# A change to a kernel

A Trainium2 kernel in raw Bass. Each change is traced through the code before it is run; then its result is given, and at the end why.

## The inputs

From the reference program:

~~~python
D_MODEL = 1024
BATCH = 1
SEQ = 256
DEPTH = 2
BRANCH_W = 512
N_BRANCH = 3
CONV_K = 3
POOL_WINDOWS = (2, 4, 8, 16)
N_POOL_GROUPS = 4
POOL_GROUP_W = BRANCH_W // N_POOL_GROUPS
N_HEADS = 8
N_KV_HEADS = 2
HEAD_DIM = 64
KV_W = N_KV_HEADS * HEAD_DIM
WINDOW = 128
BLOCK = 128
ROPE_THETA = 10000.0
NEG_INF = -1e30
D_FF = 3584
N_EXPERTS = 8
TOP_K = 2
D_FF_EXPERT = 1792
PLE_DIM = 256
EPS = 1e-6
OFF_CONV_C = BRANCH_W
OFF_CONV_U = 2 * BRANCH_W
OFF_POOL = 3 * BRANCH_W
OFF_Q = OFF_POOL + BRANCH_W
OFF_K = OFF_Q + N_HEADS * HEAD_DIM
OFF_V = OFF_K + KV_W
OFF_GATE = OFF_V + KV_W
D_IN = OFF_GATE + N_BRANCH * D_MODEL
kernel_name = 'hybrid_conv_pool_swa_moe_trunk'
_drawn_inputs = setup_inputs
def setup_inputs(seed: int = 0) -> dict:
    key = jax.random.key(seed)
    ks = jax.random.split(key, 24)
    def nrm(k, shape, scale):
        return jax.random.normal(k, shape, jnp.float32) * scale
    def gain(k, shape):
        return 1.0 + 0.01 * jax.random.normal(k, shape, jnp.float32)
    n_dense = (DEPTH + 1) // 2
    n_moe = DEPTH // 2
    return {
        'x': nrm(ks[0], (BATCH, SEQ, D_MODEL), 1.0),
        'p': nrm(ks[1], (DEPTH, BATCH, SEQ, PLE_DIM), 1.0),
        'positions': jnp.broadcast_to(jnp.arange(SEQ, dtype=jnp.int32), (BATCH, SEQ)),
        'norm_mix_g': gain(ks[2], (DEPTH, D_MODEL)),
        'w_in': nrm(ks[3], (DEPTH, D_MODEL, D_IN), D_MODEL ** -0.5),
        'conv_w': nrm(ks[4], (DEPTH, CONV_K, BRANCH_W), CONV_K ** -0.5),
        'pool_w': nrm(ks[5], (DEPTH, N_POOL_GROUPS, POOL_GROUP_W, POOL_GROUP_W), POOL_GROUP_W ** -0.5),
        'pool_scale': 1.0 + 0.1 * jax.random.normal(ks[6], (DEPTH, BRANCH_W), jnp.float32),
        'attn_sinks': nrm(ks[7], (DEPTH, N_HEADS), 1.0),
        'w_branch': nrm(ks[8], (DEPTH, N_BRANCH, BRANCH_W, D_MODEL), BRANCH_W ** -0.5),
        'w_out': nrm(ks[9], (DEPTH, D_MODEL, D_MODEL), D_MODEL ** -0.5),
        'norm_ffn_g': gain(ks[10], (DEPTH, D_MODEL)),
        'ffn_w_gu': nrm(ks[11], (n_dense, D_MODEL, 2 * D_FF), D_MODEL ** -0.5),
        'ffn_w_down': nrm(ks[12], (n_dense, D_FF, D_MODEL), D_FF ** -0.5),
        'moe_router': nrm(ks[13], (n_moe, D_MODEL, N_EXPERTS), D_MODEL ** -0.5),
        'moe_w_gu': nrm(ks[14], (n_moe, N_EXPERTS, D_MODEL, 2 * D_FF_EXPERT), D_MODEL ** -0.5),
        'moe_w_down': nrm(ks[15], (n_moe, N_EXPERTS, D_FF_EXPERT, D_MODEL), D_FF_EXPERT ** -0.5),
        'norm_ple_g': gain(ks[16], (DEPTH, D_MODEL)),
        'ple_w_proj': nrm(ks[17], (DEPTH, PLE_DIM, D_MODEL), PLE_DIM ** -0.5),
        'ple_w_gate': nrm(ks[18], (DEPTH, D_MODEL, D_MODEL), D_MODEL ** -0.5),
        'final_norm_g': gain(ks[19], (D_MODEL,)),
    }
def setup_inputs(seed=0):
    import zlib
    import numpy as np
    out = dict(_drawn_inputs(seed))
    spreads = {}
    factors = {'norm_mix_g': 2.716,
     'attn_sinks': 19.205,
     'norm_ffn_g': 13.046,
     'norm_ple_g': 200.0,
     'final_norm_g': 182.558,
     'p': 3.937,
     'ple_w_proj': 3.944,
     'ple_w_gate': 5.795}
    for name, (base, spread) in spreads.items():
        noise = np.random.default_rng([zlib.crc32(name.encode()), seed]).standard_normal(out[name].shape)
        drawn = base * np.exp(spread * noise) if base else spread * noise
        out[name] = __import__('jax').numpy.asarray(drawn.astype(out[name].dtype))
    for name, factor in factors.items():
        out[name] = (out[name] * factor).astype(out[name].dtype)
    return out
~~~

## The kernel

This version passes the check below. Parts that the changes do not touch are left out, as marked.

~~~python
from contextlib import ExitStack
import numpy as np
import concourse.bass as bass
from concourse import mybir
F32 = mybir.dt.float32
F32R = mybir.dt.float32r
I32 = mybir.dt.int32
U32 = mybir.dt.uint32
ALU = mybir.AluOpType
ACT = mybir.ActivationFunctionType
AX = mybir.AxisListType
P = 128
D = 1024
SEQ = 256
NB = SEQ // P
KD = D // P
DEPTH = 2
BW = 512
CH = BW // P
# ... lines 20 to 22 left out
EXPERTS = 8
# ... lines 24 to 33 left out
CHAN_BANKS = (4, 5, 6, 7, 2, 3, 4, 5)
POOL_EVAC = 1
OUT_BANKS = (2, 0)
PROJ_BANKS = [(0, 2), (2, 0)]
SCATTER_BANKS = (2, 6)
LOGIT_BANKS = (6, 4)
T_CHAN = 3
PIECES = 4
T_GATE = T_CHAN + 8
T_OUT = T_GATE + 18
T_FFN = [T_OUT + 4, T_OUT + 5]
T_PROJ = [T_FFN[0] + 6 * (D_FF // 512), T_OUT + 4]
# ... lines 46 to 60 left out
EXPERT_TILES = (("gate", 0, 0), ("gate", 0, 1), ("up", 0, 0), ("up", 0, 1),
                ("gate", 1, 0), ("gate", 1, 1), ("up", 1, 0), ("up", 1, 1), ("down", 0, 0), ("down", 0, 1),
                ("gate", 2, 0), ("gate", 2, 1), ("up", 2, 0), ("up", 2, 1), ("down", 1, 0), ("down", 1, 1),
                ("both", 3, 0), ("both", 3, 1), ("down", 2, 0), ("down", 2, 1), ("down", 3, 0))
# ... lines 65 to 75 left out
def turn_bank(n, blk, half):
    if n == 7:
        return 4 + 2 * half + blk
    return (6 + blk, OUT_BANKS[blk])[half] if n == 2 else (6, 4)[half] + blk
def trunk(nc, x, p, positions, norm_mix_g, w_in, conv_w, pool_w, pool_scale, attn_sinks, w_branch,
# ... lines 81 to 83 left out
    with ctx:
        def sb(name, shape, dt=F32):
            return ctx.enter_context(nc.sbuf_tensor(name, shape, dt))
        def sem(name):
            return ctx.enter_context(nc.semaphore(name))
        raw = sb("raw", [P, RAW, TILE])
        split = sb("split", [P, SPLIT, 2, TILE], F32R)
        X = sb("X", [P, NB, D])
# ... lines 92 to 94 left out
        hT = sb("hT", [P, 2, KD, SEQ], F32R)
        br = sb("br", [P, 6, CH * SEQ], F32R)
# ... lines 97 to 104 left out
        prT = sb("prT", [P, 4, P])
# ... lines 106 to 115 left out
        ident = sb("ident", [P, P])
        below = sb("below", [P, P])
        ones = sb("ones", [P, P])
        slot_row = sb("slot_row", [P, P])
# ... lines 120 to 136 left out
        logit = sb("logit", [P, NB, EXPERTS])
        top = sb("top", [P, NB, 8])
        topi = sb("topi", [P, NB, 8], U32)
        topf = sb("topf", [P, NB, 8])
        hot = sb("hot", [P, NB, 2, EXPERTS])
        wts = sb("wts", [P, NB, 4])
        comb = sb("comb", [P, NB, 1])
        sel = sb("sel", [P, NB, EXPERTS])
# ... lines 145 to 147 left out
        more_i = sb("more_i", [P, 1], I32)
        G = sb("G", [P, NB, P], F32R)
        GT = sb("GT", [P, SEQ], F32R)
# ... lines 151 to 157 stand in the diff
        pick_w = sb("pick_w", [P, 2, NB, 2])
        y_rows = nc.dram_tensor("y_rows", [SEQ, D], F32, kind="Internal").ap()
        ye_rows = [None, nc.dram_tensor("ye_rows1", [(EXPERTS - 1) * P, D], F32, kind="Internal").ap(),
# ... lines 161 to 165 left out
        vpad = M[:, 0:2, :].rearrange("p b n -> p (b n)")[:, 0:CH * (SEQ + 2)].rearrange(
            "p (c n) -> p c n", c=CH)
        cacc = [M[:, 0:2, :].rearrange("p b n -> p (b n)")[:, 1536:2048].rearrange("p (c n) -> p c n", c=2),
# ... lines 169 to 174 stand in the diff
        aT_moe = hTf[:, 2 * D:2 * D + 1024].rearrange("p (s k n) -> p s k n", s=2, k=4)
        aT_tail = hTf[:, 3 * D:3 * D + 512].rearrange("p (s k n) -> p s k n", s=2, k=2)
        rows_in, rows_out = Y[:, 0, :], Y[:, 1, :]
        brf = br[:, :, :].rearrange("p r n -> p (r n)")
        spare = [qT[:, :, :].rearrange("p c n -> p (c n)"), kT[:, :, :, :].rearrange("p h s n -> p (h s n)")]
        aT_dense = brf[:, 0:4096].rearrange("p (u s k n) -> p u s k n", u=2, s=2, k=4)
        ps = ctx.enter_context(nc.psum_tensor("ps", [P, 8, 512], F32))
# ... lines 182 to 197 left out
        turned, hT_hi, hT_lo = sem("turned"), sem("hT_hi"), sem("hT_lo")
# ... lines 199 to 212 left out
        out_done, x_out = sem("out_done"), sem("x_out")
# ... lines 214 to 220 left out
        aT_lo = [sem(f"aT_lo{i}") for i in range(3)]
        x_ffn = sem("x_ffn")
        x_moe, x_more = sem("x_moe"), sem("x_more")
# ... lines 224 to 229 stand in the diff
        route_done = [None] + [sem(f"route_done{i}") for i in (1, 2)]
        slots_ready = [None] + [sem(f"slots_ready{i}") for i in (1, 2)]
        rows_landed = [None] + [sem(f"rows_landed{i}") for i in (1, 2)]
# ... lines 233 to 248 left out
        def buffer(t, s):
            at = t - LAYER_T0[1]
            if 0 <= at < EXTRA and at % (SPLIT + 1) == 0:
                return br[:, 2 * s:2 * s + 2, :].rearrange("p r n -> p (r n)")
# ... lines 253 to 265 left out
        def wait_half(eng, b, nh, signal, n0, t, i=0, per=0):
# ... lines 267 to 282 left out
        def _(sp):
# ... lines 284 to 316 left out
            for b in range(NB):
                sp.dma_start(X[:, b, :], x[0, b * P:(b + 1) * P, :]).then_inc(x_in[b], 16)
# ... lines 319 to 372 left out
        def _(pool):
            pool.memset(ones[:, :], 1.0).then_inc(consts, 1)
            pool.memset(power[:, :], -0.5).then_inc(consts, 1)
            pool.memset(ident[:, :], 0.0).then_inc(cstep, 1)
            pool.memset(below[:, :], 1.0).then_inc(cstep, 1)
# ... lines 378 to 391 left out
            pool.affine_select(out=mask[:, :], in_=mask[:, :], compare_op=ALU.is_gt, fill=NEG,
                               base=0, pattern=[[1, SEQ]], channel_multiplier=-1).then_inc(cstep, 1)
            pool.wait_ge(cstep, 4)
            pool.affine_select(out=mask[:, :], in_=mask[:, :], compare_op=ALU.is_ge, fill=NEG,
                               base=P, pattern=[[-1, SEQ]], channel_multiplier=1).then_inc(consts, 1)
# ... lines 397 to 412 left out
            def rms(n):
                for b in range(NB):
                    pool.wait_ge(ms_ready, 2 * (NB * n + b + 1))
                    if n == 0:
                        pool.tensor_scalar(rstd[:, b:b + 1], ms[:, b, 0:1], EPS, None, ALU.add).then_inc(ms_plus, 1)
# ... lines 418 to 436 left out
            def chain(ins):
                done[0] += 1
                ins.then_inc(pool_step, 1)
                pool.wait_ge(pool_step, done[0])
# ... lines 441 to 489 left out
            for l in range(DEPTH):
                for n in range(3):
                    if l and n == 2:
                        pool.wait_ge(y_stored, 16 * NB)
                        pool.wait_ge(turned, 28)
# ... lines 495 to 509 left out
        def _(act):
            def split_hi(t, i=0, per=0, stream=1):
# ... lines 512 to 516 left out
                act.activation(buffer(t, 0), raw[:, t % RAW, :], ACT.Copy).then_inc(hi, 1)
            def turn_hi(n, places=None):
                for at, (b, half) in enumerate(turn_order(n)):
                    if places is None or at in places:
                        act.wait_ge(turned, 4 * n + at + 1)
# ... lines 522 to 527 stand in the diff
                                         scale=g_col[:, 2 * i + k:2 * i + k + 1])
                ins.then_inc(signal, 1)
            def split_gate_hi(i):
# ... lines 531 to 536 left out
            def mean_square(b, nh, ready, count, into=None):
                act.wait_ge(ready, count)
                act.activation(Y[:, b, cols(nh)] if into is None else into, X[:, b, cols(nh)], ACT.Square, scale=D ** -0.5,
                               accum_out=ms[:, b, nh:nh + 1]).then_inc(ms_ready, 1)
            def weight_exp():
                act.wait_ge(sel_ready, 3)
# ... lines 543 to 546 left out
            def store_y(b):
                act.wait_ge(y_ready, 2 * (NB * 4 + b + 1))
                act.dma_start(y_rows[b * P:(b + 1) * P, :], Y[:, b, :]).then_inc(y_stored, 16)
# ... lines 550 to 589 left out
            def expert(s, t0, i, last):
                used = STREAMS[s][3]
                for j in range(BODY_TILES):
# ... lines 593 to 608 left out
                    if j == AT_LAST:
                        act.wait_ge(a_turned[s], LAST_F + 1 + i * (LAST_F + 1))
                        act.activation(aT_tail[:, 0], ps[:, 7, 0:SEQ].rearrange("p (k n) -> p k n", k=2),
                                       ACT.Copy).then_inc(aT_hi[s], 1)
                        if not last:
                            gather_hi(s, 1, 2 + i * 2)
                    if last and s == 1 and j == AT_SILU[1]:
                        act.wait_ge(gT_turned, 1)
                        act.activation(GT[:, :], ps[:, 7, 0:SEQ], ACT.Copy).then_inc(gT_ready, 1)
                for nh in range(2):
# ... lines 619 to 622 left out
                    if last and s == 1:
                        act.activation(ye[:, 0, cols(nh)], ps[:, nh, :], ACT.Copy).then_inc(ye_hi, 1)
                    else:
                        act.wait_ge(rows_free[s], 1 + i)
                        act.activation(rows_out[:, cols(nh)], ps[:, nh, :], ACT.Copy).then_inc(down_free[s], 1)
# ... lines 628 to 669 left out
            for l in range(DEPTH):
# ... lines 671 to 680 left out
                for b in range(NB):
                    wait_product(act, b, NB - 1, kv_done, l + 1, t0 + 2)
                    act.activation(v_sb[:, b, :], ps[:, 2 + b, P:2 * P], ACT.Copy).then_inc(v_ready, 1)
# ... lines 684 to 705 left out
                for c in range(6):
                    for step in range(3):
# ... lines 708 to 718 left out
                        if at == 17:
                            turn_hi(4 * l + 1, (0, 1))
# ... lines 721 to 728 left out
                        if at == ATT_OUT:
                            act.wait_ge(att_done, l + 1)
                            for h in range(2):
                                act.activation(brv[:, 4, 2 * h:2 * h + 2, :],
                                               ps[:, 2 + h, :].rearrange("p (c n) -> p c n", c=2), ACT.Copy
                                               ).then_inc(att_hi, 1)
                if l == 0:
                    act.wait_ge(router_lo, 1)
                    act.activation(router_split[:, :, 0], router_sb[:, :, :], ACT.Copy).then_inc(router_hi, 1)
                split_hi(t0 + T_OUT + 2)
                turn_hi(4 * l + 1, (2, 3))
                split_hi(t0 + T_OUT + 3)
                for nh in range(2):
                    mean_square(0, nh, x_out, 4 * l + nh + 1)
# ... lines 743 to 759 stand in the diff
                u = t0 + T_PLE[l]
                if l:
# ... lines 762 to 769 left out
                if l == 0:
                    for nh in range(2):
                        mean_square(1, nh, x_ffn, nh + 3)
# ... lines 773 to 775 left out
                turn_hi(4 * l + 3, (0, 1))
# ... lines 777 to 780 left out
                turn_hi(4 * l + 3, (2, 3))
# ... lines 782 to 817 left out
        def _(dve):
            done = [0]
            def chain(ins):
                done[0] += 1
                ins.then_inc(dve_step, 1)
                dve.wait_ge(dve_step, done[0])
# ... lines 824 to 828 left out
            def gate_lo(t, signal, i):
                for k in range(2):
                    ins = dve.scalar_tensor_tensor(out=slot(t, 1, D)[:, k, :], in0=raw_slot(t, D)[:, k, :],
                                                   scalar=g_col[:, 2 * i + k:2 * i + k + 1],
                                                   in1=slot(t, 0, D)[:, k, :].bitcast(F32),
                                                   op0=ALU.mult, op1=ALU.subtract)
# ... lines 835 to 839 left out
            def norm(n, b):
                dve.wait_ge(g_in, 16 * n)
                dve.wait_ge(rstd_ready, NB * n + b + 1)
                for nh in range(2):
                    dve.scalar_tensor_tensor(out=Y[:, b, cols(nh)], in0=X[:, b, cols(nh)],
                                             scalar=rstd[:, b:b + 1], in1=g_row[:, cols(nh)],
                                             op0=ALU.mult, op1=ALU.mult).then_inc(y_ready, 1)
            def turn_lo(n, places=None):
                for at, (b, half) in enumerate(turn_order(n)):
                    if places is None or at in places:
                        dve.wait_ge(hT_hi, 4 * n + at + 1)
                        ks = slice(4 * half, 4 * half + 4)
                        dve.tensor_tensor(hT[:, 1, ks, b * P:(b + 1) * P],
# ... lines 853 to 858 stand in the diff
                                  pT[:, 0].bitcast(F32), ALU.subtract).then_inc(pT_lo, 1)
            def add_half_to_x(b, nh, bank, signal):
                dve.tensor_tensor(X[:, b, cols(nh)], ps[:, bank, :], X[:, b, cols(nh)], ALU.add
                                  ).then_inc(signal, 1)
            def rotate(src, dst, nh, b, nth):
# ... lines 864 to 869 left out
                for s in range(2):
                    cosb = cos1[:, b, :].unsqueeze(1).broadcast_to([P, nh, HALF])
                    sinb = sin2[:, b, s, :].unsqueeze(1).broadcast_to([P, nh, HALF])
# ... lines 873 to 875 left out
                for d in dst:
                    ins = dve.tensor_tensor(d, t1.rearrange("p h s d -> p h (s d)"),
                                            t2.rearrange("p h s d -> p h (s d)"), ALU.add)
# ... lines 879 to 883 left out
            def mask_scores(l, u):
# ... lines 885 to 892 left out
                for h in range(nh):
                    ins = dve.scalar_tensor_tensor(out=s3[:, h, :], in0=ps[:, 6, h * n:(h + 1) * n],
                                                   scalar=HD ** -0.5, in1=mask[:, SEQ - n:SEQ],
                                                   op0=ALU.mult, op1=ALU.add)
                chain(ins)
                chain(dve.tensor_reduce(mx[:, 0:nh], s3, AX.X, ALU.max))
                chain(dve.tensor_tensor(mx[:, 0:nh], mx[:, 0:nh], sinks_sb[:, h0:h0 + nh], ALU.max))
                dve.tensor_scalar(nmx[:, u % 2, 0:nh], mx[:, 0:nh], -1.0, None, ALU.mult)
                dve.tensor_tensor(esk[:, u % 2, 0:nh], sinks_sb[:, h0:h0 + nh], mx[:, 0:nh], ALU.subtract
                                  ).then_inc(masked, 1)
            def scale_probs(l, u):
                nh = 4 if u < 2 else 2
                dve.wait_ge(exped, 6 * l + u + 1)
                chain(dve.tensor_tensor(rden[:, 0:nh], den[:, u % 2, 0:nh], esk[:, u % 2, 0:nh], ALU.add))
# ... lines 907 to 911 left out
            def build_g():
                for b in range(NB):
                    ins = dve.tensor_scalar(G[:, b, :], slot_row[:, :], rank[:, b:b + 1], None, ALU.is_equal)
                ins.then_inc(g_ready, 1)
# ... lines 916 to 924 stand in the diff
                dve.wait_ge(xe_hi[s], n + half + 1)
                ks = slice(4 * half, 4 * half + 4)
                dve.tensor_tensor(xe[:, 1, ks, :], ps[:, 2 + half, :].rearrange("p (k n) -> p k n", k=4),
                                  xe[:, 0, ks, :].bitcast(F32), ALU.subtract).then_inc(xe_lo[s], 1)
            def dense(t0):
                for j in range(DENSE_N):
                    for f in range(DENSE_F):
# ... lines 932 to 937 left out
                        if j == turn_tile(f) + 1:
                            for b in range(NB):
                                dve.wait_ge(aT_hi[0], NB * f + b + 1)
                                dve.tensor_tensor(aT_dense[:, f % 2, 1, :, tokens(b)],
                                                  ps[:, 6 + b, :].rearrange("p (k n) -> p k n", k=4),
                                                  aT_dense[:, f % 2, 0, :, tokens(b)].bitcast(F32), ALU.subtract
# ... lines 944 to 952 left out
            def add_pick(s, n):
                b, k = n // 2, n % 2
                dve.wait_ge(picks_in[n % 2], 16 * (2 * (s - 1) + n // 2 + 1))
                dve.scalar_tensor_tensor(out=X[:, b, :], in0=Y[:, n % 2, :],
                                         scalar=pick_w[:, s - 1, b, k:k + 1], in1=X[:, b, :],
                                         op0=ALU.mult, op1=ALU.add).then_inc(picks_used, 1)
                dve.wait_ge(picks_used, 4 * (s - 1) + n + 1)
            def expert(s, t0, i, last):
                used = STREAMS[s][3]
                for j in range(BODY_TILES):
# ... lines 963 to 976 left out
                    if j in AT_EVICT:
                        dve.wait_ge(aT_hi[s], AT_EVICT.index(j) + 1 + i * (LAST_F + 1))
                        dve.tensor_tensor(aT_moe[:, 1], ps[:, 6, :].rearrange("p (k n) -> p k n", k=4),
                                          aT_moe[:, 0].bitcast(F32), ALU.subtract).then_inc(aT_lo[s], 1)
# ... lines 981 to 990 left out
                    if j == AT_LAST:
                        dve.wait_ge(aT_hi[s], LAST_F + 1 + i * (LAST_F + 1))
                        dve.tensor_tensor(aT_tail[:, 1], ps[:, 7, 0:SEQ].rearrange("p (k n) -> p k n", k=2),
                                          aT_tail[:, 0].bitcast(F32), ALU.subtract).then_inc(aT_lo[s], 1)
# ... lines 995 to 998 left out
                if last and s == 1:
                    for nh in range(2):
                        dve.wait_ge(ye_hi, nh + 1)
                        dve.tensor_tensor(ye[:, 1, cols(nh)], ps[:, nh, :], ye[:, 0, cols(nh)].bitcast(F32),
                                          ALU.subtract).then_inc(ye_lo, 1)
            def token_weights():
# ... lines 1005 to 1009 left out
                for b in range(NB):
                    chain(dve.tensor_scalar(comb[:, b, 0:1], hot[:, b, 0, last:], wts[:, b, 2:3], None, ALU.mult))
                    chain(dve.scalar_tensor_tensor(out=comb[:, b, 0:1], in0=hot[:, b, 1, last:],
                                                   scalar=wts[:, b, 3:4], in1=comb[:, b, 0:1],
                                                   op0=ALU.mult, op1=ALU.add))
            place, first, second, row = place2[:, 0], pick[:, 1], pick[:, 2], pick[:, 3]
            def token_rows():
                chain(dve.tensor_scalar(place2[:, 1], place, -float(P), None, ALU.add))
                chain(dve.scalar_tensor_tensor(out=row, in0=topf[:, :, 0:2], scalar=float(P), in1=place,
                                               op0=ALU.mult, op1=ALU.add))
                chain(dve.tensor_scalar(second, place, float(P), None, ALU.is_ge))
                chain(dve.tensor_scalar(first, second, -1.0, 1.0, ALU.mult, ALU.add))
                chain(dve.tensor_tensor(pick[:, 4], first, hot[:, :, :, EXPERTS - 1], ALU.mult))
                chain(dve.tensor_tensor(first, first, pick[:, 4], ALU.subtract))
            def token_picks():
                for i, mine in enumerate((first, second)):
                    if i:
                        chain(dve.tensor_scalar(row, row, -float(P), None, ALU.add))
                    chain(dve.tensor_tensor(pick[:, 5], row, mine, ALU.mult))
                    chain(dve.tensor_copy(pick_row[:, i], pick[:, 5]))
                    ins = dve.tensor_tensor(pick_w[:, i], wts[:, :, 2:4], mine, ALU.mult)
                chain(ins)
                dve.sem_inc(picked, 2)
# ... lines 1033 to 1038 stand in the diff
                for half in range(2):
                    gather_lo(s, half, 0)
                if s == 1:
# ... lines 1042 to 1050 left out
            def add_last(b, nh):
                dve.wait_ge(scattered, 2 * nh + b + 1)
                dve.scalar_tensor_tensor(
                    out=X[:, b, cols(nh)], in0=ps[:, SCATTER_BANKS[b] + nh, :],
                    scalar=comb[:, b, 0:1], in1=X[:, b, cols(nh)], op0=ALU.mult, op1=ALU.add
# ... lines 1056 to 1077 left out
            def piece_lo(k):
# ... lines 1079 to 1083 left out
                dve.tensor_tensor(split[:, 0, 1, cs], raw[:, 0, cs], split[:, 0, 0, cs].bitcast(F32),
                                  ALU.subtract).then_inc(first_lo if k < PIECES - 1 else lo_ready, 1)
# ... lines 1086 to 1124 left out
            for l in range(DEPTH):
# ... lines 1126 to 1144 left out
                for j in range(8):
# ... lines 1146 to 1157 left out
                    if j in (6, 7):
# ... lines 1159 to 1164 left out
                        dve.tensor_tensor(brv[:, 1, cs, :], ctmp, brv[:, 0, cs, :].bitcast(F32),
                                          ALU.subtract).then_inc(conv_lo, 1)
# ... lines 1167 to 1214 left out
                if l == 0:
                    dve.tensor_tensor(router_sb[:, :, :], router_sb[:, :, :],
                                      g_router[:, :].unsqueeze(2).broadcast_to([P, KD, EXPERTS]), ALU.mult
                                      ).then_inc(router_lo, 1)
                    dve.wait_ge(router_hi, 1)
                    dve.tensor_tensor(router_split[:, :, 1], router_sb[:, :, :],
                                      router_split[:, :, 0].bitcast(F32), ALU.subtract).then_inc(router_lo, 1)
                split_lo(t0 + T_OUT + 2)
                turn_lo(4 * l + 1, (2, 3))
                split_lo(t0 + T_OUT + 3)
                for nh in range(2):
                    wait_half(dve, 0, nh, out_done, 3 * l, t0 + T_OUT + 3)
                    add_half_to_x(0, nh, OUT_BANKS[0] + nh, x_out)
                norm(3 * l + 1, 0)
                split_lo(t0 + T_OUT + 4)
                if l == 0:
                    turn_lo(2, (0, 1))
                for nh in range(2):
                    if l:
                        turn_lo(6, (nh,))
                    wait_half(dve, 1, nh, out_done, 3 * l, t0 + T_OUT + 3)
                    add_half_to_x(1, nh, OUT_BANKS[1] + nh, x_out)
# ... lines 1237 to 1267 stand in the diff
                        ins = dve.tensor_tensor(nth[:, b], hot[:, b],
                                                earlier[:, b].unsqueeze(1).broadcast_to([P, 2, EXPERTS]), ALU.mult)
# ... lines 1270 to 1278 stand in the diff
                    dve.tensor_copy(more_i[:, :], most[:, 1:2]).then_inc(routed, 1)
                    split_lo(t0 + T_OUT + 5)
                    split_lo(t0 + T_OUT + 6)
# ... lines 1282 to 1292 left out
                    turn_lo(7, (0,))
                    add_last(1, 1)
                    turn_lo(7, (1,))
                    split_gate_lo(1)
                    turn_lo(7, (2, 3))
                    dve.wait_ge(x_moe, 2 * NB)
                if l == 0:
                    norm(2, 1)
                    turn_lo(3)
# ... lines 1302 to 1339 left out
        def _(pe):
# ... lines 1341 to 1348 left out
            def turn(n, src, ready, places=None):
                for at, (b, half) in enumerate(turn_order(n)):
                    if places is None or at in places:
                        pe.wait_ge(*ready(b, half))
                        for k in range(4):
                            ins = pe.transpose(ps[:, turn_bank(n, b, half), k * P:(k + 1) * P],
                                               src[:, b, (4 * half + k) * P:(4 * half + k + 1) * P],
                                               ident[:, :])
                        ins.then_inc(turned, 1)
# ... lines 1358 to 1366 left out
            def idle_work(count, bank, lhs=below, rhs=ident):
                for _ in range(count):
                    pe.matmul(ps[:, bank, 0:P], lhs[:, :], rhs[:, :], start=True, stop=True)
# ... lines 1370 to 1443 left out
            def first_gate(t0):
                for b in range(NB):
                    for half in range(2):
                        pe.wait_ge(hT_lo, 8 + 2 * b + half + 1)
# ... lines 1448 to 1475 left out
            def dense(t0):
                first_gate(t0)
                for j, (kind, f, part) in enumerate(DENSE_TILES):
# ... lines 1479 to 1495 left out
                    elif kind != "down":
                        for b in range(NB):
# ... lines 1498 to 1501 left out
                            for k in range(4):
                                ins = product(ps[:, (4 if kind == "gate" else 6) + b, :],
                                              pair(hT, 4 * part + k, tokens(b)), tile_pair(t, 512, k, slice(0, 512)),
# ... lines 1505 to 1510 left out
                            turn_dense(n)
            def lists(s):
# ... lines 1513 to 1519 stand in the diff
                pe.wait_ge(rows_landed[s], n)
                for k in range(KD):
                    ins = pe.transpose(ps[:, 2 + k // 4, k % 4 * P:(k % 4 + 1) * P],
                                       rows_in[:, k * P:(k + 1) * P], ident[:, :])
                    if k % 4 == 3:
                        ins.then_inc(gathered[s], 1)
            def turn_act(s, f, i, last):
# ... lines 1527 to 1529 left out
                for k in range(4 if f < LAST_F else 2):
                    ins = pe.transpose(ps[:, 6 if f < LAST_F else 7, k * P:(k + 1) * P],
                                       tmp[:, k * P:(k + 1) * P], ident[:, :])
                ins.then_inc(a_turned[s], 1)
            def expert(s, t0, i, last):
                _, _, lo, used = STREAMS[s]
                for j, (kind, f, part) in enumerate(EXPERT_TILES):
# ... lines 1537 to 1565 left out
                    if j == AT_ROUTE and last and s == 1:
                        pe.wait_ge(g_ready, 1)
                        for b in range(NB):
                            ins = pe.transpose(ps[:, 7, tokens(b)], G[:, b, :].bitcast(F32), ident[:, :])
# ... lines 1570 to 1573 left out
                        turn_rows(s, 32 + i * 16)
            def scatter(b, nh):
                for k in range(2):
# ... lines 1577 to 1585 stand in the diff
                                        router_split[:, k].rearrange("p s e -> p (s e)"),
                                        start=k + s == 0, stop=k + s == KD)
                if half:
                    ins.then_inc(logit_done, 1)
            def experts(s, t0):
                if s == 2:
                    lists(2)
# ... lines 1593 to 1598 left out
            def proj_part(b, nh):
                t = LAYER_T0[1] + T_PROJ[1]
                if b + nh == 0:
                    pe.wait_ge(lo_ready, t + 1)
                if nh == 0:
                    pe.wait_ge(x_out, 4 + 2 * (b + 1))
                for k in range(2):
                    ins = product(ps[:, PROJ_BANKS[1][b] + nh, :], pair(pT, k, tokens(b)),
                                  tile_pair(t, D, k, slice(nh * 512, (nh + 1) * 512)), k == 0, k == 1)
                ins.then_inc(tile_used if b and nh else proj_done, 1)
# ... lines 1609 to 1628 left out
            for l in range(DEPTH):
                t0 = LAYER_T0[l]
                for b, i in ((0, 0), (0, 1), (1, 0), (1, 1)) if l else ((0, 0), (1, 0), (0, 1), (1, 1)):
# ... lines 1632 to 1634 left out
                    pe.wait_ge(hT_lo, 16 * l + 2 * b + i + 1 if l else 2 * i + b + 1)
# ... lines 1636 to 1690 left out
                for c in range(6):
                    r, nh = c // 2, c % 2
                    for step in range(3):
# ... lines 1694 to 1708 left out
                        else:
# ... lines 1710 to 1713 left out
                            for b in range(NB):
                                if c:
                                    pe.wait_ge(merged, 12 * l + NB * (c - 1) + b + 1)
                                for k in range(CH):
                                    lh = [brv[:, 2 * r + s, k, tokens(b)] for s in range(2)]
                                    ins = product(ps[:, b, :], lh, tile_pair(t, 512, k, slice(0, 512)),
# ... lines 1720 to 1726 left out
                        if at == 15:
                            turn(4 * l + 1, M, lambda b, half: (merged, 12 * l + 8 + b + 1), (0, 1))
                quad(t0 + T_OUT, hT, OUT_BANKS,
                     {(0, 0): [(hT_lo, 16 * l + 5)],
                      (0, 1): [(hT_lo, 16 * l + 6), (merged, 12 * l + 12)],
                      (2, 0): [(hT_lo, 16 * l + 7)], (2, 1): [(hT_lo, 16 * l + 8)]}, out_done,
                     {(1, 0, 0, 0): lambda: turn(
                         4 * l + 1, M, lambda b, half: (merged, 12 * l + 10 + b + 1), (2, 3)),
                      (1, 1, 1, 1) if l else (3, 1, 0, 0): (
                          lambda: turn(6, X, lambda b, half: (x_out, 4 + 2 * b + half + 1), (0, 1))) if l else (
                          lambda: turn(2, Y, y_of(1), (0, 1)))}, QUAD_STEPS)
                if l == 1:
# ... lines 1739 to 1766 stand in the diff
                        pe.wait_ge(ye_lo, 2)
                        pe.sem_inc(tile_used2, BODY_TILES)
                        experts(2, BODY_TILES)
# ... lines 1770 to 1772 left out
                if l == 0:
                    wide(t0 + T_PROJ[0], (0,), 1, pT, PROJ_BANKS[0],
                         lambda b: [(x_ffn, 2 * b + 2)], proj_done,
                         ((0, 0, 1, 1), lambda: turn(3, Y, y_of(2), (0, 1))))
                    turn(3, Y, y_of(2), (2, 3))
# ... lines 1778 to 1782 left out
                def last_turn(*places):
                    turn(7, X, lambda b, half: (x_moe, 2 * half + b + 1), places)
# ... lines 1785 to 1811 left out
~~~

## The check

Each version is built for the chip and then run in the instruction-level simulator with its race detector on. The run must end, and the outputs must be finite and agree with the reference within bounds. A version can fail by a data race, a semaphore race, a deadlock, NaN or inf, wrong values, a read of memory that it has not written, or a refusal by the build. The simulator fills memory that was never written with NaN and refuses most reads of bytes that still belong to an earlier tile.

## Change 1, to the kernel above

~~~diff
--- before.py
+++ after.py
@@ -151,7 +151,7 @@
         tok_f = sb("tok_f", [P, NB])
         slot_tok = sb("slot_tok", [P, EXPERTS], U32)
         nth = sb("nth", [P, NB, 2, EXPERTS])
-        tok_hot = sb("tok_hot", [P, NB, 2, EXPERTS])
+        tok_hot = sb("tok_hot", [P, NB, 2, EXPERTS], F32R)
         place2 = sb("place2", [P, 2, NB, 2])
         pick = sb("pick", [P, 6, NB, 2])
         pick_row = sb("pick_row", [P, 2, NB, 2], U32)
@@ -169,6 +169,7 @@
                 tmp[:, 512:1024].rearrange("p (c n) -> p c n", c=2)]
         ctmp = tmp[:, 0:512].rearrange("p (c n) -> p c n", c=2)
         brv = br[:, :, :].rearrange("p r (c n) -> p r c n", c=CH)
+        list_hot = br[:, 0, 0:512].rearrange("p (c n) -> p c n", c=4)
         xe = br[:, 4:6, :].rearrange("p s (k n) -> p s k n", k=KD)
         hTf = hT[:, :, :, :].rearrange("p s k n -> p (s k n)")
         ye = hTf[:, 0:2 * D].rearrange("p (s n) -> p s n", s=2)
@@ -224,6 +225,7 @@
         logit_done, route_step, sel_ready, rank_done = (
             sem("logit_done"), sem("route_step"), sem("sel_ready"), sem("rank_done"))
         router_hi, router_lo = sem("router_hi"), sem("router_lo")
+        last_turned, last_hi, last_lo = sem("last_turned"), sem("last_hi"), sem("last_lo")
         routed, y_stored, tok_ready = sem("routed"), sem("y_stored"), sem("tok_ready")
         g_ready, load_done = sem("g_ready"), sem("load_done")
         lists_ready = [None] + [sem(f"lists_ready{i}") for i in (1, 2)]
@@ -522,6 +524,15 @@
                         act.activation(hT[:, 0, 4 * half:4 * half + 4, b * P:(b + 1) * P],
                                        ps[:, turn_bank(n, b, half), :].rearrange("p (k n) -> p k n", k=4),
                                        ACT.Copy).then_inc(hT_hi, 1)
+            def last_rows_hi(piece):
+                if piece:
+                    act.wait_ge(turned, 28)
+                else:
+                    act.wait_ge(last_turned, 1)
+                ks = slice(4 + 2 * piece, 6 + 2 * piece)
+                act.activation(hT[:, 0, ks, P:2 * P],
+                               ps[:, turn_bank(6, 1, 1), piece * 256:(piece + 1) * 256].rearrange(
+                                   "p (k n) -> p k n", k=2), ACT.Copy).then_inc(hT_hi if piece else last_hi, 1)
             def gate_hi(t, signal, i):
                 for k in range(2):
                     ins = act.activation(slot(t, 0, D)[:, k, :], raw_slot(t, D)[:, k, :], ACT.Copy,
@@ -743,17 +754,20 @@
                 split_hi(t0 + T_OUT + 4)
                 turn_hi(4 * l + 2, (0, 1))
                 split_hi(t0 + T_OUT + 5)
-                if l:
-                    store_y(0)
-                    turn_hi(6, (2, 3))
-                for nh in range(2):
-                    mean_square(1, nh, x_out, 4 * l + nh + 3)
-                if l == 0:
+                if l == 0:
+                    for nh in range(2):
+                        mean_square(1, nh, x_out, nh + 3)
                     turn_hi(2, (2, 3))
                     dense(t0 + T_FFN[0])
                 else:
+                    store_y(0)
+                    mean_square(1, 0, x_out, 7)
+                    turn_hi(6, (2,))
+                    mean_square(1, 1, x_out, 8)
+                    for piece in range(2):
+                        last_rows_hi(piece)
+                    store_y(1)
                     split_hi(t0 + T_OUT + 6)
-                    store_y(1)
                     weight_exp()
                     proj_out_of(1, 0)
                     experts(1, t0 + T_FFN[1])
@@ -853,6 +867,28 @@
                                           ps[:, turn_bank(n, b, half), :].rearrange("p (k n) -> p k n", k=4),
                                           hT[:, 0, ks, b * P:(b + 1) * P].bitcast(F32), ALU.subtract
                                           ).then_inc(hT_lo, 1)
+            def last_rows_lo(piece):
+                if piece:
+                    dve.wait_ge(hT_hi, 28)
+                else:
+                    dve.wait_ge(last_hi, 1)
+                ks = slice(4 + 2 * piece, 6 + 2 * piece)
+                dve.tensor_tensor(hT[:, 1, ks, P:2 * P],
+                                  ps[:, turn_bank(6, 1, 1), piece * 256:(piece + 1) * 256].rearrange(
+                                      "p (k n) -> p k n", k=2),
+                                  hT[:, 0, ks, P:2 * P].bitcast(F32), ALU.subtract
+                                  ).then_inc(hT_lo if piece else last_lo, 1)
+            def pick_two(b):
+                dve.wait_ge(logit_done, b + 1)
+                chain(dve.tensor_reduce(logit[:, b, :], ps[:, LOGIT_BANKS[b], 0:2 * EXPERTS].rearrange(
+                    "p (s e) -> p e s", s=2), AX.X, ALU.add))
+                chain(dve.max(top[:, b, :], logit[:, b, :]))
+                chain(dve.max_index(topi[:, b, :], top[:, b, :], logit[:, b, :]))
+                chain(dve.tensor_tensor(
+                    hot[:, b], slot_row[:, 0:EXPERTS].unsqueeze(1).broadcast_to([P, 2, EXPERTS]),
+                    topi[:, b, 0:2].unsqueeze(2).broadcast_to([P, 2, EXPERTS]), ALU.is_equal))
+                dve.tensor_tensor(sel[:, b, :], hot[:, b, 0, :], hot[:, b, 1, :], ALU.add
+                                  ).then_inc(sel_ready, 1)
             def p_lo(l, bank):
                 dve.wait_ge(pT_hi, l + 1)
                 dve.tensor_tensor(pT[:, 1], ps[:, bank, :].rearrange("p (k n) -> p k n", k=2),
@@ -916,9 +952,10 @@
             def build_lists(s):
                 for b in range(NB):
                     for k in range(2):
-                        ins = dve.tensor_scalar(prT[:, 2 * b + k, :], slot_row[:, :], place2[:, s - 1, b, k:k + 1],
+                        ins = dve.tensor_scalar(list_hot[:, 2 * b + k, :], slot_row[:, :], place2[:, s - 1, b, k:k + 1],
                                                 None, ALU.is_equal)
                 ins.then_inc(lists_ready[s], 1)
+            def take_lists(s):
                 dve.wait_ge(route_done[s], 1)
                 dve.tensor_copy(slot_tok[:, :], ps[:, 7, SEQ:SEQ + EXPERTS]).then_inc(slots_ready[s], 1)
             def gather_lo(s, half, n):
@@ -1033,6 +1070,7 @@
             def experts(s, t0):
                 if s == 2:
                     build_lists(2)
+                    take_lists(2)
                     dve.sem_inc(lo_ready2, BODY_TILES)
                     for t in range(2):
                         split_lo(BODY_TILES + t, stream=2)
@@ -1237,31 +1275,25 @@
                 if l == 0:
                     split_lo(t0 + T_OUT + 5)
                     norm(1, 1)
-                turn_lo(4 * l + 2, (2, 3))
+                if l == 0:
+                    turn_lo(2, (2, 3))
+                else:
+                    turn_lo(6, (2,))
+                    for piece in range(2):
+                        last_rows_lo(piece)
                 u = t0 + T_PLE[l]
                 if l == 0:
                     dense(t0 + T_FFN[0])
                     dve.wait_ge(x_ffn, 2 * NB)
                 else:
+                    norm(4, 1)
                     for b in range(NB):
-                        dve.wait_ge(logit_done, b + 1)
-                        both = ps[:, LOGIT_BANKS[b], 0:2 * EXPERTS]
-                        chain(dve.tensor_copy(logit[:, b, :], both[:, EXPERTS:]))
-                        chain(dve.tensor_tensor(logit[:, b, :], both[:, 0:EXPERTS], logit[:, b, :], ALU.add))
-                        chain(dve.max(top[:, b, :], logit[:, b, :]))
-                        chain(dve.max_index(topi[:, b, :], top[:, b, :], logit[:, b, :]))
-                        chain(dve.tensor_copy(topf[:, b, :], topi[:, b, :]))
-                        chain(dve.tensor_tensor(
-                            hot[:, b], slot_row[:, 0:EXPERTS].unsqueeze(1).broadcast_to([P, 2, EXPERTS]),
-                            topf[:, b, 0:2].unsqueeze(2).broadcast_to([P, 2, EXPERTS]), ALU.is_equal))
-                        dve.tensor_tensor(sel[:, b, :], hot[:, b, 0, :], hot[:, b, 1, :], ALU.add
-                                          ).then_inc(sel_ready, 1)
+                        pick_two(b)
                     dve.tensor_tensor(wts[:, :, 0:1], top[:, :, 1:2], top[:, :, 0:1], ALU.subtract
                                       ).then_inc(sel_ready, 1)
                     dve.wait_ge(tok_ready, NB)
                     for b in range(NB):
                         dve.tensor_scalar(tok_hot[:, b], hot[:, b], tok_f[:, b:b + 1], None, ALU.mult)
-                    norm(4, 1)
                     dve.wait_ge(rank_done, 1)
                     earlier = ps[:, 6, 64:80].rearrange("p (b e) -> p b e", b=NB)
                     for b in range(NB):
@@ -1270,9 +1302,11 @@
                     chain(ins)
                     chain(dve.tensor_reduce(place2[:, 0], nth[:, :, :, :], AX.X, ALU.add))
                     build_lists(1)
+                    take_lists(1)
                     chain(dve.scalar_tensor_tensor(out=rank[:, :], in0=earlier[:, :, EXPERTS - 1], scalar=1.0,
                                                    in1=sel[:, :, EXPERTS - 1], op0=ALU.add, op1=ALU.mult))
                     chain(dve.tensor_scalar(rank[:, :], rank[:, :], -1.0, None, ALU.add))
+                    chain(dve.tensor_copy(topf[:, :, :], topi[:, :, :]))
                     dve.wait_ge(load_done, 1)
                     chain(dve.tensor_reduce(most[:, 0:1], ps[:, 4, 64:72], AX.X, ALU.max))
                     chain(dve.tensor_scalar(most[:, 1:2], most[:, 0:1], float(P), None, ALU.is_gt))
@@ -1513,7 +1547,7 @@
                 pe.wait_ge(lists_ready[s], 1)
                 for b in range(NB):
                     for k in range(2):
-                        ins = pe.matmul(ps[:, 7, SEQ:SEQ + EXPERTS], prT[:, 2 * b + k, :], tok_hot[:, b, k, :],
+                        ins = pe.matmul(ps[:, 7, SEQ:SEQ + EXPERTS], list_hot[:, 2 * b + k, :], tok_hot[:, b, k, :],
                                         start=b + k == 0, stop=b + k == NB)
                 ins.then_inc(route_done[s], 1)
             def turn_rows(s, n):
@@ -1577,9 +1611,22 @@
                     ins = pe.matmul(ps[:, SCATTER_BANKS[b] + nh, :], GT[:, tokens(b)], ye[:, k, cols(nh)],
                                     start=k == 0, stop=k == 1)
                 ins.then_inc(scattered, 1)
+            def turn_last():
+                pe.wait_ge(x_out, 4 + 2 * NB)
+                for k in range(4):
+                    ins = pe.transpose(ps[:, turn_bank(6, 1, 1), k * P:(k + 1) * P],
+                                       X[:, 1, (4 + k) * P:(5 + k) * P], ident[:, :])
+                    if k == 1:
+                        ins.then_inc(last_turned, 1)
+                ins.then_inc(turned, 1)
             def logits(b, half):
-                pe.wait_ge(hT_lo, 24 + 2 * b + half + 1)
+                if b and half:
+                    pe.wait_ge(last_lo, 1)
+                else:
+                    pe.wait_ge(hT_lo, 24 + 2 * b + half + 1)
                 for k in range(4 * half, 4 * half + 4):
+                    if b and k == KD - 2:
+                        pe.wait_ge(hT_lo, 28)
                     for s in range(2):
                         ins = pe.matmul(ps[:, LOGIT_BANKS[b], 0:2 * EXPERTS],
                                         hT[:, s, k, tokens(b)],
@@ -1739,28 +1786,28 @@
                     pe.wait_ge(router_lo, 2)
                     turn(6, X, lambda b, half: (x_out, 4 + 2 * b + half + 1), (2,))
                     logits(0, 0)
-                    turn(6, X, lambda b, half: (x_out, 4 + 2 * b + half + 1), (3,))
+                    turn_last()
                     logits(0, 1)
                     logits(1, 0)
                     logits(1, 1)
-                    idle_work(6, 5)
                 if l == 0:
                     dense(t0 + T_FFN[0])
                 else:
+                    proj_part(0, 0)
+                    pe.wait_ge(sel_ready, 1)
+                    pe.matmul(ps[:, 6, 64:72], below[:, :], sel[:, 0, :], start=True, stop=True)
+                    pe.matmul(ps[:, 6, 72:80], ones[:, :], sel[:, 0, :], start=True, stop=False)
                     pe.wait_ge(sel_ready, 2)
-                    pe.matmul(ps[:, 6, 64:80], below[:, :], sel[:, :, :].rearrange("p b e -> p (b e)"),
-                              start=True, stop=False)
-                    pe.matmul(ps[:, 6, 72:80], ones[:, :], sel[:, 0, :], start=False, stop=True
+                    pe.matmul(ps[:, 6, 72:80], below[:, :], sel[:, 1, :], start=False, stop=True
                               ).then_inc(rank_done, 1)
+                    proj_part(0, 1)
+                    lists(1)
                     pe.matmul(ps[:, 4, 64:72], ones[:, :], sel[:, 0, :], start=True, stop=False)
                     pe.matmul(ps[:, 4, 64:72], ones[:, :], sel[:, 1, :], start=False, stop=True
                               ).then_inc(load_done, 1)
-                    idle_work(8, 5)
-                    lists(1)
-                    proj_part(0, 0)
-                    proj_part(0, 1)
                     proj_part(1, 0)
                     proj_part(1, 1)
+                    idle_work(8, 5)
                     pe.wait_ge(proj_out, NB + 1)
                     more = experts(1, t0 + T_FFN[1])
                     with pe.If(more > 0):
~~~

### Trace

1. The hunks, in order.
- `tok_hot` becomes F32R.
- New view `list_hot = br[:, 0, 0:512]`, 4 × 128 columns, F32R like `br`.
- New semaphores `last_turned`, `last_hi`, `last_lo`.
- ACT `last_rows_hi`: bank `turn_bank(6,1,1)` copied to `hT[:, 0]` in two pieces.
- ACT layer 1 order: `mean_square`, `turn_hi(6,(2,))`, pieces, `store_y(1)`.
- DVE `last_rows_lo` and `pick_two`; `is_equal` now reads `topi` (U32).
- `build_lists` writes `list_hot`; `take_lists` split off, called at once in both places.
- DVE layer 1: pieces, `norm(4, 1)` moved up, `topf` copy moved down.
- PE `lists` reads `list_hot`.
- PE `turn_last`, new waits in `logits`.
- PE layer 1: rank matmuls in bank 6 rewritten; `proj_part(0,·)`, `lists(1)`, load matmuls and `idle_work` reordered.

2. Counters. Before round 6, `turned`, `hT_hi`, `hT_lo` stand at 24. Place 2 brings each to 27. `turn_last` waits `x_out` 4 + 4 = 8, the old wait for b=1, half=1, and raises `turned` to 28. Piece 1 on ACT raises `hT_hi` to 28, piece 1 on DVE raises `hT_lo` to 28. The totals equal the old ones, so round 7 waits keep their meaning. In `logits(1, 1)`, k = 4, 5 follow `last_lo` 1 and k = 6, 7 follow `hT_lo` 28; `logits(1, 0)` waits 27. Each count has a single source.

3. The bank. `turn_bank(6, 1, 1)`: n is neither 7 nor 2, so `(6, 4)[1] + 1` = 5. The four transposes write bank 5 columns 0:128, 128:256, 256:384, 384:512, on all 128 partitions.

4. Is ACT's first read of bank 5 ordered after all PE writes to it? In `turn_last`, `if k == 1: ins.then_inc(last_turned, 1)` fires after the second transpose. Transposes k = 2 and 3 follow on the PE with no wait in front. ACT piece 0 has only `act.wait_ge(last_turned, 1)` and reads columns 0:256. Earlier ACT waits reach `turned` 27 and `x_out` 8, neither of which covers k = 2, 3. So an ACT read of columns 0:256 and PE writes of columns 256:512 of bank 5, same quadrants, are unordered. The Trainium skill, page "PSUM — Partial Sum Buffer", states that two engines on one bank × quadrant collide even at disjoint columns, and that guarding goes by bank, not by address. The passing `turn` increments `turned` only after the fourth transpose; that guard is gone for piece 0.

5. The same bank between DVE and ACT. DVE piece 0 waits `last_hi` 1 and reads columns 0:256 of bank 5. ACT piece 1 waits `turned` 28 and reads columns 256:512; it waits on nothing from DVE. Both can start as soon as ACT piece 0 ends. The same page counts a ScalarE read with a VectorE read as a collision. DVE piece 0 also has no wait covering transposes k = 2, 3, since `last_hi` implies only `last_turned`. Piece 1 on DVE is clean: `hT_hi` 28 implies `turned` 28 and ACT's last read. This gives two more unordered pairs on bank 5.

6. Bank 6, rank matmuls. `LOGIT_BANKS` = (6, 4). The first write to `ps[:, 6, 64:72]` waits `sel_ready` 1, raised at the end of `pick_two(0)`, whose chained `tensor_reduce` has finished reading bank 6. `pick_two(1)` reads bank 4 only. The second `start=True` clears the written bits of the bank but leaves columns 64:72 intact, and nothing accumulates there afterwards. Columns 72:80 get total(sel0), then the `start=False` matmul adds below·sel1, the same sum as before. DVE reads `earlier` after `rank_done`; sound.

7. Bank 4, load matmuls. They follow the `sel_ready` 2 wait, so the logit read of bank 4 is done. DVE reads after `load_done`. Its late read of `earlier` in bank 6 comes before `routed` is raised; the expert writes to bank 6 sit behind waits that are left out.

8. `proj_part(0, ·)` writes banks 2 + nh = 2, 3, now before the `sel_ready` wait. `OUT_BANKS[0]` = 2, read by `add_half_to_x(0, nh)` with `x_out` 5, 6; the wait is 4 + 2 = 6, which frees both banks. It needs `lo_ready` t+1 with t = T_OUT + 4, from `split_lo(t0 + T_OUT + 4)`, issued early on DVE. No cycle forms here.

9. Deadlock test on ACT and DVE. ACT `mean_square(1, 1, x_out, 8)` needs DVE's second add, which follows `turn_lo(6, (1,))`, met by `turn_hi(6, (0, 1))`. DVE `norm(4, 1)` waits `rstd_ready` 10, from Pool after `ms_ready` 20; both mean squares stand before the ACT pieces. `store_y(1)` waits `y_ready` 20, from `norm(4, 1)`, and `split_hi(T_OUT + 6)` behind it is consumed only after routing. `lists(1)` waits `lists_ready`, which needs `rank_done`, issued earlier; `load_done` follows `lists(1)` and DVE waits for it after `take_lists(1)`. Every wait has an earlier producer.

10. `Y[:, 1]`. `mean_square(1, ·)` writes it as scratch, `norm(4, 1)` overwrites after `rstd_ready` 10, which follows both. `store_y(0)` reads `Y[:, 0]` only.

11. `list_hot`. `br[:, 0]` was last read by the branch matmuls, which precede the out projection on the PE; DVE has waited `out_done`. But `buffer(t, 0)` also returns `br[:, 0:2]` for layer 1 tiles with at < EXTRA and at % (SPLIT + 1) == 0. If such a tile is live around T_OUT + 4 to T_OUT + 6, the lists overlap weights. EXTRA and SPLIT are left out, so this stays open.

12. Operands. Both `lists` operands are now F32R, written by DVE into F32R tiles with values 0/1 and token numbers below 256, exact at reduced precision. The output is 128 partitions × 8 columns. On further float32r matmul limits the Trainium skill does not say. `topi` as U32 beside F32 `slot_row`: the page "VectorE: DVE Perf Modes" states integer operands are converted to fp32, exact for 0 to 7; whether the builder accepts the mix is not printed. The strided reduce in `pick_two` has one PSUM input.

13. `topf` and `tok_hot`. `topf` is read by `token_rows`, whose call is left out, after the copy in the printed order. The `tok_hot` writes carry no increment; later chained DVE instructions and `lists_ready` follow them, the removed `norm(4, 1)` position having supplied only waits on `g_in` and `rstd_ready`.

14. Weighing. Counts, values and wait cycles hold. The missing order on bank 5 (steps 4, 5) exists on every schedule and is met first, before routing: ACT reads while the PE still writes the bank. The `br` overlap and a refusal over dtypes are only possible. The forecast is a PSUM bank conflict reported as a data race; a pass would need a detector that compares bytes only.

Verdict before the run: it fails with a data race (chance of passing: 22 in 100).

### Result

The version failed with a data race.

~~~text
PsumBankConflict: PSUM bank conflict (core 0): Activation READ(ps) and the earlier PE WRITE(ps) both use PSUM bank 5, partitions 0-31, and nothing orders them: the earlier instruction is PE instruction #3504 and engine Activation is only synchronized with PE instructions through #3502.
Prior Instruction I-8708 :  PE Matmult out=[dt.float32@ps_set+2944:[[4096, 128], [1, 128]]] in=[dt.float32@ident_set:[[128, 128], [1, 128]], dt.float32@X_set+1920:[[2048, 128], [1, 128]]] start_tensor_calc=True stop_tensor_calc=True is_transpose=True tile_size=(128, 128) tile_position=(0, 0)  update:S[turned]++1
Current Instruction I-1788 : ACT Activation wait:S[last_turned]>=1 out=[dt.float32r@hT_set+1152:[[4096, 128], [256, 2], [1, 128]]] in=[dt.float32@ps_set+2560:[[4096, 128], [1, 256]], 0, 1, 0] func=ActivationFunctionType.Copy  update:S[last_hi]++1
~~~

## Trying a fix

Steps 4 and 5 found it. PE #3504 is transpose k = 3, which raises `turned`; #3502 is k = 1, which raises `last_turned`, all that ACT I-1788 waits for in bank 5. The repair must give each piece its own bank, which also parts DVE from ACT.

~~~diff
--- before.py
+++ after.py
@@ -38,4 +38,5 @@
 SCATTER_BANKS = (2, 6)
 LOGIT_BANKS = (6, 4)
+LAST_BANKS = (5, 1)
 T_CHAN = 3
 PIECES = 4
@@ -532,5 +533,5 @@
                 ks = slice(4 + 2 * piece, 6 + 2 * piece)
                 act.activation(hT[:, 0, ks, P:2 * P],
-                               ps[:, turn_bank(6, 1, 1), piece * 256:(piece + 1) * 256].rearrange(
+                               ps[:, LAST_BANKS[piece], 0:256].rearrange(
                                    "p (k n) -> p k n", k=2), ACT.Copy).then_inc(hT_hi if piece else last_hi, 1)
             def gate_hi(t, signal, i):
@@ -875,5 +876,5 @@
                 ks = slice(4 + 2 * piece, 6 + 2 * piece)
                 dve.tensor_tensor(hT[:, 1, ks, P:2 * P],
-                                  ps[:, turn_bank(6, 1, 1), piece * 256:(piece + 1) * 256].rearrange(
+                                  ps[:, LAST_BANKS[piece], 0:256].rearrange(
                                       "p (k n) -> p k n", k=2),
                                   hT[:, 0, ks, P:2 * P].bitcast(F32), ALU.subtract
@@ -1615,5 +1616,5 @@
                 pe.wait_ge(x_out, 4 + 2 * NB)
                 for k in range(4):
-                    ins = pe.transpose(ps[:, turn_bank(6, 1, 1), k * P:(k + 1) * P],
+                    ins = pe.transpose(ps[:, LAST_BANKS[k // 2], k % 2 * P:(k % 2 + 1) * P],
                                        X[:, 1, (4 + k) * P:(5 + k) * P], ident[:, :])
                     if k == 1:
~~~

Piece 0 stays in bank 5 and piece 1 moves to bank 1. `x_out` 8 shows that DVE has finished reading bank 1 before the transposes write it. `proj_part(1, 1)` reuses it only after the PE has waited for `hT_lo` 28, and `idle_work(8, 5)` follows `last_lo`. No count changes. The remaining risk is a second fault hidden behind the first, in `list_hot` sharing `br` or in the reordered routing; it looks smaller than the chance of a pass. Chance of passing: 77 in 100.

The patched version passed the check.

The run confirms that the conflict on bank 5 is gone and that no second fault was hidden behind it in the check; the patched version was not run on a chip. The patch cures the fault and gives up no overlap between the pieces, only the free use of bank 1. "The repair must give each piece its own bank" is false: piece 0 could instead wait for `turned` 28, with the ACT and DVE reads ordered, at the cost of that overlap.

## Why change 1 failed

The deciding rule is in the Trainium skill, page "PSUM — Partial Sum Buffer": two engines on one bank × quadrant collide even at disjoint columns. In the kernel before the change, `turn` was protected by `ins.then_inc(turned, 1)` after the fourth transpose.

By that page a chip raises `PSUM_COLLISION` too when the accesses overlap: the run ends with status 1004 and colliding reads return mostly wrong data (not run).

The trace in hindsight. Steps 3 and 4 decided it.

Step 8 is false in "now before the `sel_ready` wait": `proj_part(0, 0)` is, but `proj_part(0, 1)` follows `pe.wait_ge(sel_ready, 2)`. Step 13 is false in "supplied only waits": `norm(4, 1)` also issued two DVE instructions raising `y_ready`. Neither affected the finding. Step 1 leaves out that `idle_work(6, 5)`, which wrote bank 5, is removed and not only reordered.

Steps 7, 11 and 13 rested on left-out lines, and step 12 assumed the values of `tok_f`. The patched version keeps `list_hot`, F32R `tok_hot` and the U32 compare, which settles steps 11 and 12 for the build and simulator only. The message does not report step 5's pairs. The patched version separates them as well.

To carry over. When a group of PE writes to PSUM gains an early semaphore increment so that a reader can start on part of it, check that no later write of the group, and no other engine's read or write, uses the same bank × quadrant without an order between them. Disjoint columns do not separate them.
